# A change to a kernel

A Trainium2 kernel in raw Bass for eight cores. Each change is traced through the code before it is run; then its result is given, and at the end why.

## The inputs

From the reference program:

~~~python
D_MODEL = 1024
BATCH = 16
SEQ = 2048
DEPTH = 1
D_FF = 2816
N_HEADS = 8
QK_NOPE_DIM = 64
QK_ROPE_DIM = 32
QK_HEAD_DIM = QK_NOPE_DIM + QK_ROPE_DIM
V_HEAD_DIM = 64
Q_LORA_RANK = 384
KV_LORA_RANK = 256
CONV_DIM = 1024
CONV_WIDTH = 3
ROPE_THETA = 10000.0
Q_BLOCK = 128
NORM_EPS = 1e-6
ATTN_OUT_DIM = N_HEADS * V_HEAD_DIM
N_BRANCHES = 2
IN_SIZES = (Q_LORA_RANK, KV_LORA_RANK, QK_ROPE_DIM, CONV_DIM, CONV_DIM, CONV_DIM, D_MODEL, D_MODEL)
IN_DIM = sum(IN_SIZES)
IN_SPLITS = tuple(int(s) for s in np.cumsum(IN_SIZES)[:-1])
kernel_name = "hybrid_mla_shortconv_macaron_block"
def setup_inputs(seed: int = 0) -> dict:
    key = jax.random.key(seed)
    ks = jax.random.split(key, 32)
    def w(k, shape, fan_in):
        return jax.random.normal(k, shape, jnp.float32) * fan_in ** -0.5
    def gain(k, n):
        return 1.0 + 0.02 * jax.random.normal(k, (n,), jnp.float32)
    positions = jnp.broadcast_to(jnp.arange(SEQ, dtype=jnp.int32)[None, :], (BATCH, SEQ))
    return {
        "x": jax.random.normal(ks[0], (BATCH, SEQ, D_MODEL), jnp.float32),
        "positions": positions,
        "ffn1_norm": gain(ks[1], D_MODEL),
        "ffn1_w_gate": w(ks[2], (D_MODEL, D_FF), D_MODEL),
        "ffn1_w_up": w(ks[3], (D_MODEL, D_FF), D_MODEL),
        "ffn1_w_down": w(ks[4], (D_FF, D_MODEL), D_FF),
        "mix_norm": gain(ks[5], D_MODEL),
        "w_in": w(ks[6], (D_MODEL, IN_DIM), D_MODEL),
        "gate_bias": 0.01 * jax.random.normal(ks[7], (N_BRANCHES * D_MODEL,), jnp.float32),
        "q_a_norm": gain(ks[8], Q_LORA_RANK),
        "w_uq": w(ks[9], (Q_LORA_RANK, N_HEADS * QK_HEAD_DIM), Q_LORA_RANK),
        "kv_a_norm": gain(ks[10], KV_LORA_RANK),
        "w_uk": w(ks[11], (KV_LORA_RANK, N_HEADS * QK_NOPE_DIM), KV_LORA_RANK),
        "w_uv": w(ks[12], (KV_LORA_RANK, N_HEADS * V_HEAD_DIM), KV_LORA_RANK),
        "q_head_norm": gain(ks[13], QK_HEAD_DIM),
        "k_head_norm": gain(ks[14], QK_HEAD_DIM),
        "w_proj_attn": w(ks[15], (ATTN_OUT_DIM, D_MODEL), ATTN_OUT_DIM),
        "conv_w": w(ks[16], (CONV_WIDTH, CONV_DIM), CONV_WIDTH),
        "w_proj_conv": w(ks[17], (CONV_DIM, D_MODEL), CONV_DIM),
        "w_out": w(ks[18], (D_MODEL, D_MODEL), D_MODEL),
        "ffn2_norm": gain(ks[19], D_MODEL),
        "ffn2_w_gate": w(ks[20], (D_MODEL, D_FF), D_MODEL),
        "ffn2_w_up": w(ks[21], (D_MODEL, D_FF), D_MODEL),
        "ffn2_w_down": w(ks[22], (D_FF, D_MODEL), D_FF),
    }
~~~

## The kernel

This version passes the check below. Parts that the changes do not touch are left out, as marked.

~~~python
import math
import numpy as np
import concourse.bass as bass
import concourse.mybir as mybir
from concourse.bass_utils import run_bass_kernel_spmd
F32 = mybir.dt.float32
BF16 = mybir.dt.bfloat16
I32 = mybir.dt.int32
AF = mybir.ActivationFunctionType
ALU = mybir.AluOpType
AX = mybir.AxisListType
NCORES = 8
S = 2048
D = 1024
DFF = 2816
NH = 8
DQK = 96
QL = 384
KVL = 256
TOK = 4096
G = 512
TPG = G // 128
NG = TOK // G
GPS = S // G
NTILE = TOK // 128
NFC = DFF // 128
EPS = 1e-6
NSLOT = 4
SLOTF = 5632
SM_SHIFT = math.sqrt(96.0)
KR = [(0, 4), (4, 11), (11, 22)]
NDELAY = 2
P_G1, P_GM, P_G2 = 0, 8, 16
P_GQ, P_GKV = 24, 27
P_GQH, P_GKH = 29, 125
P_GB = 221
P_CW = 237
P_INVF = 261
P_ID = 277
P_TRI = 405
P_GQC = 533
P_GKC = 534
NPAR = 535
class Dep:
    __slots__ = ("name", "w", "r", "excl")
    def __init__(self, name="", excl=False):
        self.name = name
        self.w = {}
        self.r = {}
        self.excl = excl
class Eng:
    def __init__(self, name):
        self.name = name
        self.sem = None
        self.count = 0
        self.ops = []
        self.known = {}
class FW:
    def __init__(self, nc):
        self.nc = nc
        self.sems = {}
        self.E = {k: Eng(k) for k in ("pe", "act", "dve", "pool", "sp")}
        for k, e in self.E.items():
            if k != "sp":
                e.sem = self.new_sem("e_" + k)
        self.dma_vals = {}
        self.nwaits = 0
        self.nops = 0
    def new_sem(self, name):
        self.sems[name] = self.nc.alloc_semaphore(name)
        return name
    def new_dma_sem(self, name):
        k = self.new_sem("d_" + name)
        self.dma_vals[k] = 0
        return k
    def _collect(self, eng, reads, writes):
        deps = {}
        def add(semk, val):
            if deps.get(semk, 0) < val:
                deps[semk] = val
# ... lines 81 to 99 left out
    def _emit_waits(self, eng, deps):
        for semk, val in deps.items():
            if eng.known.get(semk, 0) >= val:
                continue
            for e2 in self.E.values():
                if e2.sem == semk:
                    assert val <= e2.count, f"wait on unsignaled event {semk} {val}>{e2.count}"
            eng.known[semk] = val
            h = self.sems[semk]
            eng.ops.append(lambda e, h=h, val=val: e.wait_ge(h, val))
            self.nwaits += 1
    @staticmethod
    def _flat(lst):
        out = []
        for d in lst:
            if isinstance(d, (list, tuple)):
                out.extend(FW._flat(d))
            else:
                out.append(d)
        return out
    def op(self, engname, fn, reads=(), writes=(), signal=True):
        eng = self.E[engname]
        reads = self._flat(reads)
        writes = self._flat(writes)
        self._emit_waits(eng, self._collect(eng, reads, writes))
        self.nops += 1
        if signal:
            eng.count += 1
            val = eng.count
            h = self.sems[eng.sem]
            eng.ops.append(lambda e, fn=fn, h=h: fn(e).then_inc(h, 1))
        else:
            val = eng.count + 1
            eng.ops.append(lambda e, fn=fn: fn(e))
        ev = (val, eng.name)
        for d in writes:
            d.w = {eng.sem: ev}
            d.r = {}
        for d in reads:
            if any(d is w_ for w_ in writes):
                continue
            d.r[eng.sem] = ev
        return ev
    def dma(self, issuer, semk, fns, reads=(), writes=()):
        eng = self.E[issuer]
        reads = self._flat(reads)
        writes = self._flat(writes)
        self._emit_waits(eng, self._collect(eng, reads, writes))
        h = self.sems[semk]
        for fn in fns:
            self.dma_vals[semk] += 16
            eng.ops.append(lambda e, fn=fn, h=h: fn(e).then_inc(h, 16))
        ev = (self.dma_vals[semk], "dma:" + semk)
        for d in writes:
            d.w = {semk: ev}
            d.r = {}
        for d in reads:
            if any(d is w_ for w_ in writes):
                continue
            d.r[semk] = ev
        return ev
    def wait(self, engname, reads):
        eng = self.E[engname]
        self._emit_waits(eng, self._collect(eng, self._flat(reads), ()))
    def final_wait(self, engname, semks):
        eng = self.E[engname]
        for semk in semks:
            h = self.sems[semk]
            v = self.dma_vals[semk]
            if v > 0:
                eng.ops.append(lambda e, h=h, v=v: e.wait_ge(h, v))
    def replay(self):
        with self.nc.Block() as block:
            @block.tensor
            def _(e):
                for f in self.E["pe"].ops:
                    f(e)
            @block.scalar
            def _(e):
                for f in self.E["act"].ops:
                    f(e)
            @block.vector
            def _(e):
                for f in self.E["dve"].ops:
                    f(e)
            @block.gpsimd
            def _(e):
                for f in self.E["pool"].ops:
                    f(e)
            @block.sync
            def _(e):
                for f in self.E["sp"].ops:
                    f(e)
FFN_GU = 2 * 8 * 128
FFN_D = NFC * 128
RING = 14336
UQKV = 3 * 768 + 2 * 1024
NWS = 16
def piece_sizes():
# ... lines 199 to 212 left out
    return sz
def stage_order(ng):
    st = [("f1", 0)]
    if ng > 1:
        st.append(("f1", 1))
    for g in range(ng):
        st.append(("mx", g))
        if g >= 1 and g + 1 < ng:
            st.append(("f1", g + 1))
        st.append(("f2", g))
    return st
def pack_weights(inp):
    f32 = np.float32
    def kt(w):
        K, N = w.shape
        return w.reshape(K // 128, 128, N).transpose(1, 0, 2)
# ... lines 229 to 266 left out
    def col(v, n):
        return np.asarray(v, f32).reshape(n, 128).T
# ... lines 269 to 288 left out
def build_program(ng=NG, order=None):
# ... lines 290 to 298 left out
    WTOT = o
    x_d = nc.dram_tensor("x", [NG, 128, 8, G], F32, kind="ExternalInput").ap()
    pos_d = nc.dram_tensor("pos", [128, NTILE], I32, kind="ExternalInput").ap()
    par_d = nc.dram_tensor("par", [128, NPAR], F32, kind="ExternalInput").ap()
    ws_d = nc.dram_tensor("ws", [128, WTOT], F32, kind="ExternalInput").ap()
    out_d = nc.dram_tensor("out", [NG, 128, 8, G], F32, kind="ExternalOutput").ap()
    fw = FW(nc)
# ... lines 306 to 317 left out
    cosT = sb("cosT", [128, NTILE, 16], F32)
    d_sin, d_cos = Dep("sin"), Dep("cos")
# ... lines 320 to 327 left out
    hTb = [sb(f"hT{i}", [128, 8, G], BF16) for i in range(2)]
    d_hTb = [[Dep(f"hT{i}_{c}") for c in range(8)] for i in range(2)]
    actT = sb("actT", [128, NFC, G], BF16)
    d_act = [Dep(f"act{c}") for c in range(NFC)]
    KT = sb("KT", [128, NH, S], BF16)
    d_KT = [Dep(f"KT{t}") for t in range(S // 128)]
    Vc = sb("Vc", [128, S // 128, NH, 65], BF16)
    d_V = [Dep(f"V{t}") for t in range(S // 128)]
    QT = sb("QT", [128, NH, G], BF16)
# ... lines 337 to 387 left out
    def act_view(c0, nch, dtype, n):
        ap = actT[:, c0:c0 + nch, :].rearrange("p a b -> p (a b)")
        if dtype == F32:
            ap = ap.bitcast(F32)
        return ap[:, 0:n], [d_act[c] for c in range(c0, c0 + nch)]
    conv_f = convT[:].rearrange("p a b -> p (a b)")
    SQ = conv_f[:, 0:3072].bitcast(F32).rearrange("p (h d) -> p h d", h=16)
# ... lines 395 to 414 left out
    xcs = [units[0][0], units[1][0]]
    d_xcs = [units[0][1], units[1][1]]
# ... lines 417 to 439 left out
    banks = [nc.alloc_psum_tensor(f"bank{i}", [128, 512], F32) for i in range(8)]
    d_bank = [Dep(f"bank{i}", excl=True) for i in range(8)]
    ALLB = tuple(range(8))
    def psum(pool=ALLB):
        i = pools.get(pool, 0)
        pools[pool] = i + 1
        i = pool[i % len(pool)]
        return banks[i], d_bank[i]
    def bview(bank):
        return bank[:].bitcast(BF16).rearrange("p (a b) -> p a b", a=8)
# ... lines 450 to 452 left out
    s_xout = [[fw.new_dma_sem(f"xout{i}_{c}") for c in range(8)] for i in range(2)]
    ws = {"next": 0, "use": 0, "head": 0, "live": [], "old": [], "held": []}
    wdep = {}
    def w_fill(limit=None):
        while ws["next"] < (len(order) if limit is None else limit):
            i = ws["next"]
            F = sizes[order[i]]
# ... lines 460 to 481 left out
    def w_release(i):
        for e in ws["live"]:
            if e[2] == i:
                ws["live"].remove(e)
                ws["old"].append(e)
                return
# ... lines 488 to 503 left out
    def rsqrt_small(dst, d_dst, src, d_src, n, mul):
        ra = n_ra[:, 0:n]
        op("act", lambda e: e.activation(out=ra, in_=src, func=AF.Ln, scale=mul, bias=epsT[:]),
           reads=[d_src, d_epsT], writes=[d_nra])
        op("act", lambda e: e.activation(out=dst, in_=ra, func=AF.Exp, scale=-0.5), reads=[d_nra], writes=[d_dst])
    def norm_sq(xb, c, ai=0):
        dst, d_dst = (accs[ai], d_accs[ai]) if c == 0 else (sqb[c % 2], d_sq[c % 2])
        op("act", lambda e: e.activation(out=dst[:], in_=xres[xb][:, c, :], func=AF.Square),
           reads=[d_x[xb][c]], writes=[d_dst])
    def norm_add(c, ai=0):
        acc, d_acc = accs[ai], d_accs[ai]
        b = c % 2
        op("dve", lambda e: e.tensor_tensor(out=acc[:], in0=acc[:], in1=sqb[b][:], op=ALU.add),
           reads=[d_acc, d_sq[b]], writes=[d_acc])
    def norm_stat(xb, c, ai=0):
        norm_sq(xb, c, ai)
        if c > 0:
            norm_add(c, ai)
    def gain_only(xb, hb, gcol, c, eng, d_g):
        g_ = par[:, gcol + c:gcol + c + 1]
        if eng == "act":
            op("act", lambda e: e.activation(out=hTb[hb][:, c, :], in_=xres[xb][:, c, :], func=AF.Copy, scale=g_),
               reads=[d_x[xb][c], d_g], writes=[d_hTb[hb][c]])
        else:
            op("dve", lambda e: e.tensor_scalar(out=hTb[hb][:, c, :], in0=xres[xb][:, c, :], scalar1=g_, scalar2=None, op0=ALU.mult),
               reads=[d_x[xb][c], d_g], writes=[d_hTb[hb][c]])
    def ln_table():
        op("act", lambda e: e.activation(out=n_ra[:, 0:1], in_=epsT[:], func=AF.Ln), reads=[d_epsT], writes=[d_nra])
    def rms_of(pb, dpb):
        op("act", lambda e: e.activation(out=rbc[:], in_=pb[:], func=AF.Ln, bias=epsT[:]),
           reads=[dpb, d_epsT], writes=[d_rbc])
        op("act", lambda e: e.activation(out=rbc[:], in_=rbc[:], func=AF.Exp, scale=-0.5),
           reads=[d_rbc], writes=[d_rbc])
    def norm_direct(pb, dpb):
        op("pe", lambda e: e.matmul(pb[:], lhsT=onesD[:], rhs=accs[0][:], start=True, stop=False),
           reads=[d_ones, d_accs[0]], writes=[dpb], signal=False)
        op("pe", lambda e: e.matmul(pb[:], lhsT=onesD[:], rhs=sqb[1][:], start=False, stop=True),
           reads=[d_ones, d_sq[1]], writes=[dpb])
        rms_of(pb, dpb)
    def norm_finish(pool):
        pb, dpb = psum(pool)
        for i in range(3):
            op("pe", lambda e, i=i: e.matmul(pb[:], lhsT=onesB[:], rhs=acc3[i], start=(i == 0), stop=(i == 2)),
               reads=[d_onesB, d_acc3[i]], writes=[dpb], signal=(i == 2))
        rms_of(pb, dpb)
    def norm_split(ai=0, parts=None):
        acc, d_acc = accs[ai], d_accs[ai]
        p3, d3 = (acc3, d_acc3) if parts is None else parts
        op("dve", lambda e: e.tensor_copy(out=p3[0], in_=acc[:]), reads=[d_acc], writes=[d3[0]])
        op("dve", lambda e: e.tensor_tensor(out=acc[:], in0=acc[:], in1=p3[0], op=ALU.subtract),
           reads=[d_acc, d3[0]], writes=[d_acc])
        op("dve", lambda e: e.tensor_copy(out=p3[1], in_=acc[:]), reads=[d_acc], writes=[d3[1]])
        op("dve", lambda e: e.tensor_tensor(out=p3[2], in0=acc[:], in1=p3[1], op=ALU.subtract),
           reads=[d_acc, d3[1]], writes=[d3[2]])
    if ng > 1:
        hTb.append(KT[:, :, S - G:S])
        d_hTb.append([[Dep(f"hT2_{c}"), d_KT[12:16]] for c in range(8)])
    hN = KT[:, :, S // 2:S // 2 + G]
    d_hN = [Dep(f"hN{c}") for c in range(8)]
    d_KTn = d_KT[8:12]
    def norm_apply(xb, hb, gcol, c):
        dst, d_dst = (hN, [d_hN[c]] + (d_KTn if c == 0 else [])) if hb is None else (hTb[hb], [d_hTb[hb][c]])
        op("dve", lambda e: e.scalar_tensor_tensor(out=dst[:, c, :], in0=xres[xb][:, c, :],
                                                    scalar=par[:, gcol + c:gcol + c + 1], in1=rbc[:],
                                                    op0=ALU.mult, op1=ALU.mult),
           reads=[d_x[xb][c], d_rbc, d_par], writes=d_dst)
    FB, AB = (0, 1, 2, 3), (4, 5, 6, 7)
    def ffn(xb, hb, f, sched, stats_after=False, tail_store=None, cold=None):
        hT, d_hT = hTb[hb], d_hTb[hb]
        def gu_mm(parts, ks, h_, d_h, last=()):
            for k in ks:
                for (a_, wv, dw, pb, dpb) in parts:
                    op("pe", lambda e, k=k, a_=a_, wv=wv, pb=pb: e.matmul(pb[:], lhsT=wv[:, a_, k, :], rhs=h_[:, k, :],
                                                                          start=(k == 0), stop=(k == 7)),
                       reads=[dw, d_h[k], last if k == 7 else ()], writes=[dpb], signal=(k == 7))
        def gu_ev(c, bg, dbg, bu, dbu):
            b = c % 2
            op("act", lambda e: e.activation(out=sg[b][:], in_=bg[:], func=AF.Silu), reads=[dbg], writes=[d_sg[b]])
            op("dve", lambda e: e.tensor_tensor(out=actT[:, c, :], in0=sg[b][:], in1=bu[:], op=ALU.mult),
               reads=[d_sg[b], dbu], writes=[d_act[c]])
            for t in sched.get(c, ()):
                t()
        def scaled_ev(c, part, bg, dbg, bu, dbu):
            b = c % 2
            if part != 1:
                op("dve", lambda e: e.tensor_tensor(out=sg[b][:], in0=bg[:], in1=rbc[:], op=ALU.mult),
                   reads=[dbg, d_rbc], writes=[d_sg[b]])
                op("act", lambda e: e.activation(out=sg[b][:], in_=sg[b][:], func=AF.Silu), reads=[d_sg[b]], writes=[d_sg[b]])
                op("dve", lambda e: e.tensor_tensor(out=sqb[b][:], in0=bu[:], in1=rbc[:], op=ALU.mult),
                   reads=[dbu, d_rbc], writes=[d_sq[b]])
            if part != 0:
                op("dve", lambda e: e.tensor_tensor(out=actT[:, c, :], in0=sg[b][:], in1=sqb[b][:], op=ALU.mult),
                   reads=[d_sg[b], d_sq[b]], writes=[d_act[c]])
        def parts_of(c, bks=None, keep=()):
            wt, dw = w_get(f"{f}gu{c}", keep=keep)
            wv = wt.rearrange("p (a k m) -> p a k m", a=2, k=8)
            return [(a_, wv, dw) + (psum(FB) if bks is None else (banks[bks[a_]], d_bank[bks[a_]])) for a_ in range(2)]
        c0 = 0
        if cold is not None:
            gcol, ksplit = cold
            ps = [parts_of(0, (1, 2)), parts_of(1, (3, 4), keep=(f"{f}gu0",))]
            if ksplit == 8:
# ... lines 606 to 608 left out
                gu_mm(ps[1], range(4, 8), hT, d_hT)
            else:
                gu_mm(ps[0] + ps[1], range(ksplit), hT, d_hT)
                norm_direct(banks[7], d_bank[7])
# ... lines 613 to 618 left out
            for c in range(8):
                norm_apply(xb, None, gcol, c)
            scaled_ev(0, 1, *(ps[0][0][3:] + ps[0][1][3:]))
            for c in range(1, 4):
                scaled_ev(c, 2, *(ps[c][0][3:] + ps[c][1][3:]))
            for c in range(4):
                for t in sched.get(c, ()):
                    t()
            hT, d_hT = hN, d_hN
            pools[FB] = 1
            c0 = 4
        for c in range(c0, NFC):
            p = parts_of(c)
            gu_mm(p[0:1], range(8), hT, d_hT)
            gu_mm(p[1:2], range(8), hT, d_hT, d_KTn if cold is not None and c == NFC - 1 else ())
            gu_ev(c, *(p[0][3:] + p[1][3:]))
        for c in range(8):
# ... lines 636 to 638 left out
            for kc in range(NFC):
                op("pe", lambda e, kc=kc, wv=wv, ab=ab: e.matmul(ab[:], lhsT=wv[:, kc, :], rhs=actT[:, kc, :],
                                                                 start=(kc == 0), stop=(kc == NFC - 1)),
                   reads=[dw, d_act[kc]], writes=[dab], signal=(kc == NFC - 1))
            op("dve", lambda e, c=c, ab=ab: e.scalar_tensor_tensor(
                out=xres[xb][:, c, :], in0=ab[:], scalar=0.5, in1=xres[xb][:, c, :], op0=ALU.mult, op1=ALU.add),
# ... lines 645 to 647 left out
            if tail_store is not None:
                tail_store(c)
            for t in sched.get(NFC + c, ()):
                t()
        for n in sorted(sched):
            if n >= NFC + 8:
                for t in sched[n]:
                    t()
    def latents(hb, g):
        gi = g % GPS
        tile0 = g * TPG
        hT, d_hT = hTb[hb], d_hTb[hb]
        ST = {}
        def lat_pe(j):
# ... lines 662 to 664 left out
            for k in range(8):
                op("pe", lambda e, k=k: e.matmul(pl[:], lhsT=wv[:, k, :], rhs=hT[:, k, :], start=(k == 0), stop=(k == 7)),
                   reads=[dw, d_hT[k]], writes=[dpl], signal=(k == 7))
            ai = 0 if j < 3 else 1
            first = j in (0, 3)
            b = j % 2
            dst, d_dst = (accs[ai], d_accs[ai]) if first else (sqb[b], d_sq[b])
            op("act", lambda e: e.activation(out=dst[:], in_=pl[:], func=AF.Square,
                                              scale=math.sqrt(float(KVL) / QL) if j < 3 else 1.0),
               reads=[dpl], writes=[d_dst])
            op("act", lambda e: e.activation(out=lt5[:, j, :], in_=pl[:], func=AF.Copy, scale=par[:, P_GQ + j:P_GQ + j + 1]),
               reads=[dpl, d_par], writes=[d_lt5[j]])
            if not first:
                op("dve", lambda e: e.tensor_tensor(out=accs[ai][:], in0=accs[ai][:], in1=sqb[b][:], op=ALU.add),
                   reads=[d_accs[ai], d_sq[b]], writes=[d_accs[ai]])
        def lat_stat():
            ps, dps = psum((6,))
            ST["ss"] = (ps, dps)
            for n in range(8):
                p3, d3 = (acc3, d_acc3) if n < 4 else (acc3k, d_acc3k)
                tt = n % 4
                for i in range(3):
                    op("pe", lambda e, n=n, i=i, p3=p3, tt=tt: e.matmul(ps[:, n:n + 1], lhsT=p3[i][:, tt * 128:(tt + 1) * 128],
                                                                        rhs=onecB[:], start=(n == 0 and i == 0), stop=(n == 7 and i == 2),
                                                                        skip_group_check=True),
                       reads=[d3[i], d_onecB], writes=[dps], signal=(n == 7 and i == 2))
        def kr_pe():
            wt, dw = w_get("kr")
            wv = wt.rearrange("p (k m) -> p k m", k=8)
            pl, dpl = psum((7,))
            for tt in range(TPG):
                for k in range(8):
                    op("pe", lambda e, k=k, tt=tt: e.matmul(pl[:, tt * 32:(tt + 1) * 32], lhsT=hT[:, k, tt * 128:(tt + 1) * 128],
                                                            rhs=wv[:, k, :], start=(k == 0), stop=(k == 7)),
                       reads=[dw, d_hT[k]], writes=[dpl], signal=(tt == TPG - 1 and k == 7))
            op("dve", lambda e: e.tensor_copy(out=krf[:], in_=pl[:, 0:128].rearrange("p (t d) -> p t d", t=TPG)),
               reads=[dpl], writes=[d_krf])
        def lat_fin():
            ps, dps = ST["ss"]
            rsqrt_small(rl[:, 0:8], d_rl, ps[:, 0:8], dps, 8, 1.0 / KVL)
            b4 = [128, TPG, 32]
            kb_ = rt[0].rearrange("p (t d) -> p t d", t=TPG)
            op("dve", lambda e: e.tensor_tensor(out=kb_, in0=krf[:], in1=par[:, None, P_GKH + 64:P_GKH + 96].broadcast_to(b4),
                                                 op=ALU.mult), reads=[d_krf, d_par], writes=d_rt[0])
            cs, sn = cosT[:, tile0:tile0 + TPG, :], sinT[:, tile0:tile0 + TPG, :]
            tm = [rt[1][:, i * 64:(i + 1) * 64].rearrange("p (t d) -> p t d", t=TPG) for i in range(2)]
            tm += [rt[2][:, i * 64:(i + 1) * 64].rearrange("p (t d) -> p t d", t=TPG) for i in range(2)]
            rope(kbr[:, :, 0:16], kbr[:, :, 16:32], kb_[:, :, 0:16], kb_[:, :, 16:32], cs, sn, tm,
                 [d_rt[1], d_rt[1], d_rt[2], d_rt[2]], [d_rt[0], d_cos, d_sin], [d_kbr])
        def t_mm(tt):
            tsl = slice(tt * 128, (tt + 1) * 128)
            st = gi * TPG + tt
            pk, dpk = psum(AB)
            pq0, dpq0 = psum(AB)
            pq1, dpq1 = psum(AB)
            pv, dpv = psum(AB)
            for j in range(2):
                op("pe", lambda e, j=j: e.matmul(pk[:], lhsT=lt5[:, 3 + j, tsl], rhs=wkv[:, j, 0:512],
# ... lines 723 to 733 left out
            rq, rk = rl[:, tt:tt + 1], rl[:, 4 + tt:5 + tt]
            op("act", lambda e: e.activation(out=SQ[:, 8:16, 64:96], in_=krf[:, tt, None, :].broadcast_to([128, NH, 32]),
                                              func=AF.Square), reads=[d_krf], writes=[d_SQ])
            op("act", lambda e: e.activation(out=SQ[:, 8:16, 0:64], in_=pk[:].rearrange("p (h d) -> p h d", h=NH),
                                              func=AF.Square, scale=rk), reads=[dpk, d_rl], writes=[d_SQ])
            for (pq, dpq, o) in ((pq0, dpq0, 0), (pq1, dpq1, 4)):
                op("act", lambda e, pq=pq, o=o: e.activation(out=SQ[:, o:o + 4, :],
                                                             in_=pq[:, 0:384].rearrange("p (h d) -> p h d", h=4),
                                                             func=AF.Square, scale=rq), reads=[dpq, d_rl], writes=[d_SQ])
            op("act", lambda e: e.activation(out=Vc[:, st, :, 0:64], in_=pv[:].rearrange("p (h d) -> p h d", h=NH),
                                              func=AF.Copy, scale=rk), reads=[dpv, d_rl], writes=[d_V[st]])
            ST[tt] = (pk, dpk, pq0, dpq0, pq1, dpq1)
        def t_stat(tt):
            op("dve", lambda e: e.tensor_reduce(out=ssh[:, 0:16], in_=SQ[:], axis=AX.X, op=ALU.add), reads=[d_SQ], writes=[d_ssh])
            rsqrt_small(rh[:, 0:16], d_rh, ssh[:, 0:16], d_ssh, 16, 1.0 / DQK)
        def t_q(tt):
# ... lines 750 to 760 left out
            op("dve", lambda e: e.tensor_tensor(out=qr_t[:], in0=qr_t[:],
                                                 in1=par[:, None, P_GQH + 64:P_GQH + 96].broadcast_to([128, NH, 32]), op=ALU.mult),
               reads=[d_qr, d_par], writes=[d_qr])
            cosb = cosT[:, gt_, None, :].broadcast_to([128, NH, 16])
            sinb = sinT[:, gt_, None, :].broadcast_to([128, NH, 16])
            rope(qf[:, :, 64:80], qf[:, :, 80:96], qr_t[:, :, 0:16], qr_t[:, :, 16:32], cosb, sinb,
                 [t.rearrange("p (h d) -> p h d", h=NH) for t in rt], d_rt, [d_qr, d_cos, d_sin], [d_qf])
        def t_k(tt):
            pk, dpk, pq0, dpq0, pq1, dpq1 = ST.pop(tt)
# ... lines 770 to 780 left out
        def t_tr(tt):
            st = gi * TPG + tt
            tsl = slice(tt * 128, (tt + 1) * 128)
            tq, d_tq = psum(AB)
            tk, d_tk = psum(AB)
            tqv, tkv = bview(tq), bview(tk)
            for h in range(NH):
# ... lines 788 to 792 left out
            op("dve", lambda e: e.tensor_scalar(out=QT[0:96, :, tsl], in0=tqv[0:96, :, :],
                                                 scalar1=par[0:96, P_GQC:P_GQC + 1], scalar2=None, op0=ALU.mult),
               reads=[d_tq, d_par], writes=[d_QT[tt]])
            op("act", lambda e: e.activation(out=KT[0:96, :, st * 128:(st + 1) * 128], in_=tkv[0:96, :, :], func=AF.Copy,
                                              scale=par[0:96, P_GKC:P_GKC + 1]),
               reads=[d_tk, d_par], writes=[d_KT[st]])
        return lat_pe, lat_stat, kr_pe, lat_fin, t_mm, t_stat, t_q, t_k, t_tr
    def latent_sched(xb, hb, g, norm):
        lat_pe, lat_stat, kr_pe, lat_fin, t_mm, t_stat, t_q, t_k, t_tr = latents(hb, g)
        L = lambda f, *a: (lambda: f(*a))
        sc = {4: [L(lat_pe, 0), L(lat_pe, 1)],
              5: [L(lat_pe, 2), L(lat_pe, 3)],
              6: [L(lat_pe, 4), L(kr_pe), L(norm_split, 0)],
              7: [L(norm_split, 1, (acc3k, d_acc3k))],
              8: [lat_stat, lat_fin]}
        if norm:
            sc[0] = [L(norm_split, 1)]
            sc[1] = [L(norm_finish, (4, 5))]
            sc[2] = [L(norm_apply, xb, hb, P_GM, c) for c in range(5)]
            sc[3] = [L(norm_apply, xb, hb, P_GM, c) for c in range(5, 8)]
        for tt in range(TPG):
            s0 = 9 + 5 * tt
            for i, f in ((0, t_mm), (1, t_stat), (2, t_q), (3, t_k)):
                sc.setdefault(s0 + i, []).append(L(f, tt))
            sc.setdefault(s0 + 5, []).append(L(t_tr, tt))
        return sc
    def rope(dst1, dst2, t1, t2, cosb, sinb, tmp, d_tmp, reads, writes, eng="dve"):
        a, b_, c_, d_ = tmp
        da, db, dc, dd = d_tmp
        op(eng, lambda e: e.tensor_tensor(out=a, in0=t1, in1=cosb, op=ALU.mult), reads=reads, writes=[da])
        op(eng, lambda e: e.tensor_tensor(out=b_, in0=t2, in1=sinb, op=ALU.mult), reads=reads, writes=[db])
        op(eng, lambda e: e.tensor_tensor(out=c_, in0=t1, in1=sinb, op=ALU.mult), reads=reads, writes=[dc])
        op(eng, lambda e: e.tensor_tensor(out=d_, in0=t2, in1=cosb, op=ALU.mult), reads=reads, writes=[dd])
        op(eng, lambda e: e.tensor_tensor(out=dst1, in0=a, in1=b_, op=ALU.subtract), reads=[da, db], writes=writes)
        op(eng, lambda e: e.tensor_tensor(out=dst2, in0=c_, in1=d_, op=ALU.add), reads=[dc, dd], writes=writes)
    SB_, OB_, CB_ = (0, 1, 2), (3, 4), (5, 6, 7)
    def mixer(xb, hb, g, side_m4):
        gi = g % GPS
        hT, d_hT = hTb[hb], d_hTb[hb]
        dq = []
        def conv_stream():
            for u in range(24):
                c, i_ = u // 3, u % 3
                b = c % 2
                if i_ == 0:
                    wt, dw = w_get(f"conv{c}")
                    wv = wt.rearrange("p (k i m) -> p k i m", k=8, i=3)
                    cb = []
                if i_ == 1:
                    while dq:
                        dq.pop(0)()
                cb.append(psum(CB_))
                pb_, dpb_ = cb[i_]
                wi = (0, 2, 1)[i_]
                for k in range(8):
                    op("pe", lambda e, k=k, wv=wv, pb_=pb_, wi=wi: e.matmul(pb_[:], lhsT=wv[:, k, wi, :], rhs=hT[:, k, :],
                                                                           start=(k == 0), stop=(k == 7)),
                       reads=[dw, d_hT[k]], writes=[dpb_], signal=(k == 7))
                    if k == 7 and i_ == 0:
                        op("dve", lambda e, b=b, pb_=pb_: e.tensor_copy(out=xcs[b][:], in_=pb_[:]), reads=[dpb_], writes=[d_xcs[b]])
                    elif k == 7 and i_ == 1:
                        conv_gate(c, b, cb)
                    elif k == 7 and i_ == 2:
                        dq.append(lambda c=c, b=b, pb_=pb_, dpb_=dpb_: op("dve", lambda e: e.tensor_tensor(
                            out=convT[:, c, :], in0=pb_[:], in1=zb[b][:], op=ALU.mult), reads=[dpb_, d_zb[b]], writes=[d_conv[c]]))
                    yield
        def conv_gate(c, b, cb):
            pg, dpg = cb[1]
            cw0 = P_CW + c * 3
            if gi == 0:
                op("dve", lambda e: e.memset(ub[b][:, 0:2], 0.0), writes=[d_ub[b]])
            else:
                op("dve", lambda e: e.tensor_copy(out=ub[b][:, 0:2], in_=carry[:, c, :]), reads=[d_carry[c]], writes=[d_ub[b]])
            op("dve", lambda e: e.tensor_tensor(out=ub[b][:, 2:514], in0=pg[:], in1=xcs[b][:], op=ALU.mult),
               reads=[dpg, d_xcs[b]], writes=[d_ub[b]])
            dq.append(lambda: op("dve", lambda e: e.tensor_copy(out=carry[:, c, :], in_=ub[b][:, 512:514]),
                                 reads=[d_ub[b]], writes=[d_carry[c]]))
            dq.append(lambda: op("dve", lambda e: e.tensor_scalar(out=zb[b][:], in0=ub[b][:, 0:512],
                                                                   scalar1=par[:, cw0:cw0 + 1], scalar2=None, op0=ALU.mult),
                                 reads=[d_ub[b], d_par], writes=[d_zb[b]]))
            for k_ in (1, 2):
                dq.append(lambda k_=k_: op("dve", lambda e: e.scalar_tensor_tensor(
                    out=zb[b][:], in0=ub[b][:, k_:k_ + 512], scalar=par[:, cw0 + k_:cw0 + k_ + 1], in1=zb[b][:],
                    op0=ALU.mult, op1=ALU.add), reads=[d_ub[b], d_par, d_zb[b]], writes=[d_zb[b]]))
        qb = gi
        nkt = 4 * qb + 4
        sc = 1.0 / math.sqrt(DQK)
        steps = [(h, kt) for h in range(NH) for kt in range(nkt)]
        st_state = {}
        def emit_S(si):
            h, kt = steps[si]
            jmin = max(0, kt - 4 * qb)
            c0 = jmin * 128
            n = 512 - c0
            ps, dps = psum(SB_)
            op("pe", lambda e: e.matmul(ps[:, 0:n], lhsT=KT[0:96, h, kt * 128:(kt + 1) * 128], rhs=QT[0:96, h, c0:512],
                                        start=True, stop=True),
               reads=[d_KT[kt]] + d_QT[jmin:], writes=[dps])
            pb = si % 4
            op("act", lambda e: e.activation(out=pt[pb][:, 0:n], in_=ps[:, 0:n], func=AF.Exp, scale=sc, bias=negM[:]),
               reads=[dps, d_negM], writes=[d_pt[pb]])
            if kt >= 4 * qb:
                op("dve", lambda e: e.tensor_tensor(out=pt[pb][:, 0:128], in0=pt[pb][:, 0:128], in1=trib[:], op=ALU.mult),
                   reads=[d_pt[pb], d_tri], writes=[d_pt[pb]])
            st_state[si] = (pb, jmin)
        LOOK = 3
        nxt = 0
        i_ = pools.get(AB, 0)
        free = [AB[(i_ + n) % 4] for n in range(2)]
        pools[CB_] = [n for n in range(3) if CB_[n] in free][0]
        conv = conv_stream()
        cm = 0
        ns = len(steps)
        for si, (h, kt) in enumerate(steps):
            if si == 0:
# ... lines 908 to 912 left out
                nxt = 3
            while cm < 192 and (cm < 12 or cm * (ns - 3) < si * 192):
                next(conv)
                cm += 1
            while nxt < ns and nxt <= si + LOOK:
                emit_S(nxt)
                nxt += 1
            for _ in range(1 if ns >= 64 else 2):
                if dq:
                    dq.pop(0)()
# ... lines 923 to 926 left out
            for j in range(jmin, 4):
                last = (kt == 4 * qb + j)
                op("pe", lambda e, j=j, jmin=jmin, pb=pb, kt=kt, h=h, Ov=Ov, last=last: e.matmul(
                    Ov[:, j, :], lhsT=pt[pb][:, (j - jmin) * 128:(j - jmin + 1) * 128], rhs=Vc[:, kt, h, :],
                    start=(kt == 0 and j == 0), stop=last, skip_group_check=True),
                   reads=[d_pt[pb], d_V[kt]], writes=[dOb], signal=(j == 3))
            if kt == nkt - 1:
# ... lines 934 to 941 left out
        def attn_tr():
            for j in range(TPG):
                tb_, d_tb = psum(ALLB)
                tv = bview(tb_)
                for fc in range(4):
                    op("pe", lambda e, j=j, fc=fc, tv=tv: e.transpose(out=tv[:, fc, :], in_=attn_tok[:, j, fc * 128:(fc + 1) * 128],
                                                                     identity=identb[:]),
                       reads=[d_atok[j], d_id], writes=[d_tb], signal=(fc == 3))
                op("act", lambda e, j=j, tv=tv: e.activation(out=attnT[:, :, j * 128:(j + 1) * 128], in_=tv[:, 0:4, :], func=AF.Copy),
                   reads=[d_tb], writes=[d_attnT[j]])
        pools[ALLB] = 0
        for c in range(8):
# ... lines 954 to 959 left out
            for k in range(8):
                op("pe", lambda e, k=k, wv=wv, pga=pga: e.matmul(pga[:], lhsT=wv[:, 12 + k, :], rhs=hT[:, k, :],
                                                                 start=(k == 0), stop=(k == 7)),
                   reads=[dw, d_hT[k]], writes=[dpga], signal=(k == 7))
            op("act", lambda e, b=b, c=c, pga=pga: e.activation(out=sa[b][:], in_=pga[:], func=AF.Sigmoid,
                                                                 bias=par[:, P_GB + c:P_GB + c + 1]),
               reads=[dpga, d_par], writes=[d_sa[b]])
# ... lines 967 to 970 left out
            if c == 0:
                attn_tr()
            op("act", lambda e, b=b, c=c, pgb=pgb: e.activation(out=sbb[b][:], in_=pgb[:], func=AF.Sigmoid,
                                                                 bias=par[:, P_GB + 8 + c:P_GB + 9 + c]),
               reads=[dpgb, d_par], writes=[d_sbb[b]])
# ... lines 976 to 980 left out
            for k in range(4):
                op("pe", lambda e, k=k, wv=wv, pya=pya: e.matmul(pya[:], lhsT=wv[:, 8 + k, :], rhs=attnT[:, k, :],
                                                                 start=(k == 0), stop=(k == 3)),
                   reads=[dw] + d_attnT, writes=[dpya], signal=(k == 3))
            op("dve", lambda e, b=b, pyb=pyb: e.tensor_tensor(out=m2[b][:], in0=pyb[:], in1=sbb[b][:], op=ALU.mult),
               reads=[dpyb, d_sbb[b]], writes=[d_m2[b]])
            op("dve", lambda e, b=b, pya=pya: e.tensor_tensor(out=m1[b][:], in0=pya[:], in1=sa[b][:], op=ALU.mult),
               reads=[dpya, d_sa[b]], writes=[d_m1[b]])
            op("dve", lambda e, b=b, c=c: e.tensor_tensor(out=mrgT[:, c, :], in0=m1[b][:], in1=m2[b][:], op=ALU.add),
               reads=[d_m1[b], d_m2[b]], writes=[d_mrg[c]] + (d_QT if c == 0 else []))
            for t in side_m4.get(c, ()):
                t()
        def wo_mm(c, ks, wv, dw, po, dpo):
            for k in ks:
                op("pe", lambda e, k=k: e.matmul(po[:], lhsT=wv[:, k, :], rhs=mrgT[:, k, :], start=(k == 0), stop=(k == 7)),
                   reads=[dw, d_mrg[k]] + (d_QT if c == 7 and k == 7 else []), writes=[dpo], signal=(k == 7))
        def wo_ev(c, po, dpo):
            op("dve", lambda e: e.tensor_tensor(out=xres[xb][:, c, :], in0=po[:], in1=xres[xb][:, c, :], op=ALU.add),
               reads=[dpo, d_x[xb][c]], writes=[d_x[xb][c]])
            for t in side_m4.get(8 + c, ()):
                t()
        WB = (4, 5, 6, 7, 0, 1, 6, 0)
        first = []
        for c in range(3):
            wt, dw = w_get(f"wo{c}", keep=("wo0", "wo1"))
            first.append((c, wt.rearrange("p (k m) -> p k m", k=8), dw, banks[WB[c]], d_bank[WB[c]]))
        for (c, wv, dw, po, dpo) in first:
            wo_mm(c, range(7), wv, dw, po, dpo)
        for (c, wv, dw, po, dpo) in first:
            wo_mm(c, (7,), wv, dw, po, dpo)
            wo_ev(c, po, dpo)
        for c in range(3, 8):
            wt, dw = w_get(f"wo{c}")
            wv = wt.rearrange("p (k m) -> p k m", k=8)
            po, dpo = banks[WB[c]], d_bank[WB[c]]
            wo_mm(c, range(8), wv, dw, po, dpo)
            wo_ev(c, po, dpo)
        pools[FB] = 1
    def load_x(g, c):
        xb = g % 2
        fw.dma("sp", s_xin[xb][c], [lambda e: e.dma_start(out=xres[xb][:, c, :], in_=x_d[g, :, c, :])], writes=[d_x[xb][c]])
    def store_x(g, c):
        xb = g % 2
        fw.dma("sp", s_xout[xb][c], [lambda e: e.dma_start(out=out_d[g, :, c, :], in_=xres[xb][:, c, :])], reads=[d_x[xb][c]])
    s_parg = fw.new_dma_sem("parg")
    load_x(0, 0)
    fw.dma("sp", s_parg, [lambda e: e.dma_start(out=par[:, 0:P_GQH], in_=par_d[:, 0:P_GQH])], writes=[d_parg])
    for c in range(1, 8):
        load_x(0, c)
    fw.dma("sp", s_set, [lambda e: e.dma_start(out=par[:, P_GQH:NPAR], in_=par_d[:, P_GQH:NPAR]),
                         lambda e: e.dma_start(out=pos_t[:], in_=pos_d[:, :])], writes=[d_par[0], d_pos])
    op("dve", lambda e: e.memset(hTb[1][:, 0, :], 0.0), writes=[d_hTb[1][0]])
    op("dve", lambda e: e.memset(epsT[:], EPS), writes=[d_epsT])
    op("dve", lambda e: e.memset(onesD[:], 1.0 / D), writes=[d_ones])
    op("dve", lambda e: e.memset(onesB[:], 1.0 / D), writes=[d_onesB])
    op("dve", lambda e: e.memset(onecB[:], 1.0), writes=[d_onecB])
    op("dve", lambda e: e.memset(Vc[:, :, :, 64:65], 1.0), writes=d_V)
    for i in range(20):
        op("pe", lambda e: e.matmul(banks[7][:], lhsT=hTb[1][:, 0, 0:128], rhs=hTb[1][:, 0, :], start=True, stop=True),
           reads=[d_hTb[1][0]], writes=[d_bank[7]])
    if not recording:
        w_fill(1)
        fw.wait("pool", [d_x[0][2]])
        w_fill(2)
        fw.wait("pool", [d_x[0][6]])
        w_fill()
    ln_table()
    for c in range(8):
        gain_only(0, 0, P_G1, c, "dve" if c % 2 else "act", d_parg)
        norm_sq(0, c)
        if 1 < c:
            norm_add(c - 1)
    op("dve", lambda e: e.tensor_copy(out=identb[:], in_=par[:, P_ID:P_ID + 128]), reads=[d_par], writes=[d_id])
    op("dve", lambda e: e.tensor_copy(out=trib[:], in_=par[:, P_TRI:P_TRI + 128]), reads=[d_par], writes=[d_tri])
    op("dve", lambda e: e.memset(negM[:], -SM_SHIFT), writes=[d_negM])
    op("dve", lambda e: e.tensor_copy(out=posf[:], in_=pos_t[:]), reads=[d_pos], writes=[d_posf])
    TWO_PI = 2.0 * math.pi
    C1 = 6.28125
    C2 = TWO_PI - C1
    def angles():
        op("dve", lambda e: e.tensor_tensor(out=tA[:], in0=posf[:, :, None].broadcast_to([128, NTILE, 16]),
                                             in1=par[:, None, P_INVF:P_INVF + 16].broadcast_to([128, NTILE, 16]), op=ALU.mult),
           reads=[d_posf, d_par], writes=d_tA)
    def reduce_angle(shift):
        op("dve", lambda e: e.tensor_scalar(out=tB[:], in0=tA[:], scalar1=shift, scalar2=None, op0=ALU.add),
           reads=d_tA, writes=d_tB)
        op("dve", lambda e: e.tensor_scalar(out=tI[:], in0=tB[:], scalar1=1.0 / TWO_PI, scalar2=None, op0=ALU.mult),
           reads=d_tB, writes=d_tI)
        op("dve", lambda e: e.tensor_copy(out=tC[:], in_=tI[:]), reads=d_tI, writes=d_tC)
        op("dve", lambda e: e.scalar_tensor_tensor(out=tB[:], in0=tC[:], scalar=-C1, in1=tB[:], op0=ALU.mult, op1=ALU.add),
           reads=[d_tC, d_tB], writes=d_tB)
        op("dve", lambda e: e.scalar_tensor_tensor(out=tB[:], in0=tC[:], scalar=-C2, in1=tB[:], op0=ALU.mult, op1=ALU.add),
           reads=[d_tC, d_tB], writes=d_tB)
        op("dve", lambda e: e.tensor_scalar(out=tB[:], in0=tB[:], scalar1=-3.1415925, scalar2=3.1415925, op0=ALU.max, op1=ALU.min),
           reads=d_tB, writes=d_tB)
    def sine(dst, d_dst):
        op("act", lambda e: e.activation(out=dst[:], in_=tB[:], func=AF.Sin), reads=d_tB, writes=[d_dst])
    def load_uqkv():
        fw.dma("pool", s_uq, [lambda e: e.dma_start(out=uqkv[:], in_=ws_d[:, offs["uqkv"]:offs["uqkv"] + UQKV])],
               writes=[d_uqkv])
    def merged(*ds):
        out = {}
        for d in ds:
            for k, v in d.items():
                out.setdefault(k, []).extend(v)
        return out
    L = lambda f, *a: (lambda: f(*a))
    stages = stage_order(ng)
    hb_of = {st: i % 2 for i, st in enumerate(stages)}
    if ng > 1:
        hb_of[("mx", 1)] = 2
    def plain_norm(xb, hb, gcol, stats):
        sc = {}
        n = 0
        if stats:
            for c in range(8):
                sc[c // 2] = sc.get(c // 2, []) + [L(norm_stat, xb, c)]
            n = 4
        sc[n] = sc.get(n, []) + [norm_split]
        sc[n + 1] = [L(norm_finish, AB)]
        for c in range(8):
            sc[n + 2 + c // 2] = sc.get(n + 2 + c // 2, []) + [L(norm_apply, xb, hb, gcol, c)]
        return sc
    for i, (kind, g) in enumerate(stages):
        xb = g % 2
        hb = hb_of[(kind, g)]
        nk, ng_ = stages[i + 1] if i + 1 < len(stages) else (None, None)
        if nk is not None:
            nhb = hb_of[(nk, ng_)]
        if kind == "mx":
            if nk == "f1":
                sm_ = plain_norm(ng_ % 2, nhb, P_G1, True)
            else:
                sm_ = {}
                for c in range(8):
                    sm_[8 + c] = [L(gain_only, xb, nhb, P_G2, c, "act", d_par), L(norm_sq, xb, c)]
                    if c > 1:
                        sm_[8 + c].append(L(norm_add, c - 1))
                sm_[15].append(ln_table)
                if g + 1 < ng:
                    sm_[0] = [L(norm_split, 1)]
                    sm_[1] = [L(norm_finish, AB)]
                    for c in range(8):
                        sm_.setdefault(2 + c // 2, []).append(L(norm_apply, (g + 1) % 2, 2, P_GM, c))
            mixer(xb, hb, g, sm_)
            continue
        if nk == "mx" and kind == "f1" and ng_ == g:
            sched = {}
        elif nk == "mx":
            sched = latent_sched(ng_ % 2, nhb, ng_, stages[i - 1] != ("mx", g))
        elif nk == "f2":
            sched = plain_norm(ng_ % 2, nhb, P_G2, True)
        elif nk == "f1":
            sched = plain_norm(ng_ % 2, nhb, P_G1, True)
        else:
            sched = {}
        cold = (P_G1, 8) if i == 0 else (P_G2, 4) if kind == "f2" and stages[i - 1] == ("mx", g) else None
        if i == 0:
            if ng > 1:
                nsched = {10 + n: t for n, t in sched.items()}
                for c in range(8):
                    def lx(c=c):
                        fw.wait("sp", [d_act[1 + c]])
                        load_x(1, c)
                    nsched[1 + c] = nsched.get(1 + c, []) + [lx]
                sched = nsched
            for n, t in ((8, angles), (9, L(reduce_angle, 0.0)), (11, L(sine, sinT, d_sin)),
                         (12, L(reduce_angle, 0.5 * math.pi)), (14, L(sine, cosT, d_cos)), (12, load_uqkv)):
                sched[n] = sched.get(n, []) + [t]
        if kind == "f1":
            ffn(xb, hb, "f1", sched, stats_after=True, cold=cold)
        else:
            def tail(c, g=g):
                store_x(g, c)
                if c == 7 and g + 2 < ng:
                    for c_ in range(8):
                        load_x(g + 2, c_)
            ffn(xb, hb, "f2", sched, tail_store=tail, cold=cold)
    if recording:
        return order
    fw.final_wait("sp", [s for l in s_xout for s in l])
    assert ws["use"] == len(order)
    fw.replay()
    return nc, WTOT, fw
_CACHE = {}
def kernel(**inputs):
    x = np.asarray(inputs["x"], np.float32)
    positions = np.asarray(inputs["positions"], np.int32)
    if "nc" not in _CACHE:
        _CACHE["nc"] = build_program(order=build_program())
    nc, WTOT, fw = _CACHE["nc"]
    ws = pack_weights(inputs)
    assert ws.shape == (128, WTOT), (ws.shape, WTOT)
    par = pack_params(inputs)
    in_maps = []
    for c in range(NCORES):
        xc = x[2 * c:2 * c + 2].reshape(NG, G, 8, 128).transpose(0, 3, 2, 1)
        pc = np.ascontiguousarray(positions[2 * c:2 * c + 2].reshape(NTILE, 128).T)
        in_maps.append({"x": np.ascontiguousarray(xc), "pos": pc, "par": par, "ws": ws})
    res = run_bass_kernel_spmd(nc, in_maps, core_ids=list(range(NCORES)))
    out = np.stack([np.asarray(r["out"], np.float32).transpose(0, 3, 2, 1).reshape(2, S, D) for r in res.results], axis=0)
    return out.reshape(16, S, D)
~~~

## The check

Each version is built for the chip and then run in the instruction-level simulator with its race detector on. The run must end, and the outputs must be finite and agree with the reference within bounds. A version can fail by a data race, a semaphore race, a deadlock, NaN or inf, wrong values, a read of memory that it has not written, or a refusal by the build. The simulator fills memory that was never written with NaN and refuses most reads of bytes that still belong to an earlier tile.

## Change 1, to the kernel above

~~~diff
--- before.py
+++ after.py
@@ -849,7 +849,11 @@
                                                                            start=(k == 0), stop=(k == 7)),
                        reads=[dw, d_hT[k]], writes=[dpb_], signal=(k == 7))
                     if k == 7 and i_ == 0:
-                        op("dve", lambda e, b=b, pb_=pb_: e.tensor_copy(out=xcs[b][:], in_=pb_[:]), reads=[dpb_], writes=[d_xcs[b]])
+                        if gi <= 1:
+                            op("act", lambda e, b=b, pb_=pb_: e.activation(out=xcs[b][:], in_=pb_[:], func=AF.Copy),
+                               reads=[dpb_], writes=[d_xcs[b]])
+                        else:
+                            op("dve", lambda e, b=b, pb_=pb_: e.tensor_copy(out=xcs[b][:], in_=pb_[:]), reads=[dpb_], writes=[d_xcs[b]])
                     elif k == 7 and i_ == 1:
                         conv_gate(c, b, cb)
                     elif k == 7 and i_ == 2:
@@ -1023,6 +1027,7 @@
         xb = g % 2
         fw.dma("sp", s_xout[xb][c], [lambda e: e.dma_start(out=out_d[g, :, c, :], in_=xres[xb][:, c, :])], reads=[d_x[xb][c]])
     s_parg = fw.new_dma_sem("parg")
+    s_tr = fw.new_dma_sem("tr")
     load_x(0, 0)
     fw.dma("sp", s_parg, [lambda e: e.dma_start(out=par[:, 0:P_GQH], in_=par_d[:, 0:P_GQH])], writes=[d_parg])
     for c in range(1, 8):
@@ -1089,7 +1094,7 @@
     hb_of = {st: i % 2 for i, st in enumerate(stages)}
     if ng > 1:
         hb_of[("mx", 1)] = 2
-    def plain_norm(xb, hb, gcol, stats):
+    def plain_norm(xb, hb, gcol, stats, pool=AB):
         sc = {}
         n = 0
         if stats:
@@ -1097,7 +1102,7 @@
                 sc[c // 2] = sc.get(c // 2, []) + [L(norm_stat, xb, c)]
             n = 4
         sc[n] = sc.get(n, []) + [norm_split]
-        sc[n + 1] = [L(norm_finish, AB)]
+        sc[n + 1] = [L(norm_finish, pool)]
         for c in range(8):
             sc[n + 2 + c // 2] = sc.get(n + 2 + c // 2, []) + [L(norm_apply, xb, hb, gcol, c)]
         return sc
@@ -1109,7 +1114,7 @@
             nhb = hb_of[(nk, ng_)]
         if kind == "mx":
             if nk == "f1":
-                sm_ = plain_norm(ng_ % 2, nhb, P_G1, True)
+                sm_ = plain_norm(ng_ % 2, nhb, P_G1, True, (0,))
             else:
                 sm_ = {}
                 for c in range(8):
@@ -1119,7 +1124,7 @@
                 sm_[15].append(ln_table)
                 if g + 1 < ng:
                     sm_[0] = [L(norm_split, 1)]
-                    sm_[1] = [L(norm_finish, AB)]
+                    sm_[1] = [L(norm_finish, (0,))]
                     for c in range(8):
                         sm_.setdefault(2 + c // 2, []).append(L(norm_apply, (g + 1) % 2, 2, P_GM, c))
             mixer(xb, hb, g, sm_)
@@ -1137,28 +1142,33 @@
         cold = (P_G1, 8) if i == 0 else (P_G2, 4) if kind == "f2" and stages[i - 1] == ("mx", g) else None
         if i == 0:
             if ng > 1:
-                nsched = {10 + n: t for n, t in sched.items()}
+                nsched = {16 + n: t for n, t in sched.items()}
                 for c in range(8):
                     def lx(c=c):
-                        fw.wait("sp", [d_act[1 + c]])
+                        fw.wait("sp", [d_act[4 + 3 * c // 2]])
                         load_x(1, c)
-                    nsched[1 + c] = nsched.get(1 + c, []) + [lx]
+                    nsched[4 + 3 * c // 2] = nsched.get(4 + 3 * c // 2, []) + [lx]
                 sched = nsched
             for n, t in ((8, angles), (9, L(reduce_angle, 0.0)), (11, L(sine, sinT, d_sin)),
-                         (12, L(reduce_angle, 0.5 * math.pi)), (14, L(sine, cosT, d_cos)), (12, load_uqkv)):
+                         (12, L(reduce_angle, 0.5 * math.pi)), (14, L(sine, cosT, d_cos)), (26, load_uqkv)):
                 sched[n] = sched.get(n, []) + [t]
         if kind == "f1":
             ffn(xb, hb, "f1", sched, stats_after=True, cold=cold)
         else:
             def tail(c, g=g):
                 store_x(g, c)
+                if g == ng - 1 and c == 3:
+                    for i in range(16):
+                        fw.dma("sp", s_tr, [lambda e, i=i: e.dma_start_transpose(out=KT[:, i // 2, (i % 2) * 128:(i % 2) * 128 + 128],
+                                                                                 in_=hTb[0][:, 0, 128:256])],
+                               reads=[d_hTb[0][0]] if i == 0 else [], writes=d_KT if i == 0 else [])
                 if c == 7 and g + 2 < ng:
                     for c_ in range(8):
                         load_x(g + 2, c_)
             ffn(xb, hb, "f2", sched, tail_store=tail, cold=cold)
     if recording:
         return order
-    fw.final_wait("sp", [s for l in s_xout for s in l])
+    fw.final_wait("sp", [s for l in s_xout for s in l] + [s_tr])
     assert ws["use"] == len(order)
     fw.replay()
     return nc, WTOT, fw
~~~

### Trace

1. The hunks, in order.
 - `conv_stream`: for `gi <= 1` the copy of a conv bank into `xcs[b]` moves from VectorE to ScalarE.
 - `s_tr`: one new DMA semaphore.
 - `plain_norm`: gains `pool=AB`, passed to `norm_finish`.
 - Mixer side schedules: both `norm_finish` calls now take pool `(0,)`, which is bank 0.
 - Stage 0: the norm schedule shifts by 16 instead of 10. The `load_x(1, c)` slots become `4 + 3 * c // 2`, and `load_uqkv` moves from slot 12 to 26.
 - `tail`: for the last group at c == 3, 16 SP transposes go from `hTb[0][:, 0, 128:256]` to `KT[:, i // 2, (i % 2) * 128 ...]`.
 - `final_wait`: adds `s_tr`.

2. `xcs` copy. The ScalarE op has `reads=[dpb_], writes=[d_xcs[b]]`. It is emitted after the k == 7 matmul, which has `signal=(k == 7)`, so its PE wait refers to a counted event.
 - For c=0, u=0, b=0 the bank is `cb[0]`. `conv_gate(0, 0, cb)` at u=1 reads `d_xcs[b]` on VectorE and so waits for ScalarE.
 - At c=2, b=0 again, the new write has the c=0 VectorE read in `d_xcs[0].r`. At c=7, b=1, the same holds for c=5.
 - `Copy` from fp32 PSUM to SBUF is legal on ScalarE, and the Trainium skill's activation page lists copy among the filler functions of every table set, so `Exp` needs no other set.
 - `xcs` is `units[0][0]` and `units[1][0]` with the units' own deps. The definition of `units` is left out. No printed use of those bytes goes under another name without a Dep.

3. Can the ScalarE copy form a cycle with the attention `Exp` ops? It waits on a PE matmul already emitted, and every wait in this framework refers to an event emitted earlier. The assert in `_emit_waits` enforces that for engine semaphores. With every wait pointing backwards in one global order, no cycle can form.

4. Bank 0 in the mixer sides. `norm_finish` emits three matmuls into the bank, then `rms_of` reads it at once, so nothing stays live after the call. Does bank 0 hold someone's live data when it is called?
 - It runs at m4 slot 1 (before an f2) or slot 5 (before an f1: n=4, so 5).
 - `for t in side_m4.get(c, ())` comes after the `m1`, `m2` and `mrgT` ops of that c, so the readers of `pga`, `pgb`, `pya` and `pyb` are already emitted.
 - The matmul has `writes=[dpb]` and waits for the earlier readers of bank 0. The next user waits for the `Ln` read in turn.
 - Allocation lines in that loop are left out, but the printed order consumes all four banks before the side call. The `wo` banks are taken only after the loop.

5. Pool counters. `pools[AB]` now advances one less per mixer. Who depends on its phase?
 - The mixer takes `free` as two consecutive AB banks: {4,5}, {5,6}, {6,7} or {7,4}. Each contains one of `CB_ = (5, 6, 7)`, so `[...][0]` never indexes an empty list.
 - `t_mm` takes four AB banks, which is all of them whatever the phase. `pk`, `pq0` and `pq1` stay live until `t_k` three slots later.
 - `t_tr(tt)` is appended to slot s0+5 before `t_mm(tt+1)`, so its two banks are requested after `t_k` has released the live ones. The phase changes nothing there.
 - The down projection's allocation is left out. If it drew from AB, four held banks would be clobbered for any phase, so the new phase is not what decides it.

6. Stage 0 loads. `4 + 3 * c // 2` parses as 4 + (3c)//2: slots 4, 5, 7, 8, 10, 11, 13, 14 for c = 0..7.
 - Cold start leaves `c0 = 4`, so slots 4 onward run in the main loop, where `gu_ev(c)` writes `d_act[c]` before its tasks. `fw.wait("sp", [d_act[4 + 3 * c // 2]])` thus refers to an emitted event.
 - The wait and the slot use the same expression.

7. Stage 0 norm. `plain_norm` keys 0..9 become 16..25.
 - The first `norm_stat(1, 0)` is at slot 16. The last load is at slot 14, so each read of `xres[1]` follows its load's emission and waits on `d_x`.
 - Split is at 20, finish at 21 and applies at 22..25, which are the down slots NFC+0..NFC+3. Slots up to 29 exist.
 - Stage 1 reads `hTb[1]` only after that. `hTb[1]` chunk 0's warm-up readers on PE are covered by `d_hTb[1][0]`.
 - `rbc`, `accs` and `sqb` were last used by the cold chunks under their deps. Does `acc3` at slot 20 share bytes with `actT`? Its definition is left out, and no printed line places it there.

8. Angles and `load_uqkv`. Angle tasks remain at 8, 9, 11, 12 and 14. The weight load at slot 26 writes `d_uqkv`. The first printed consumer is `t_mm(0)` in stage 1's `latent_sched`, slot 9, so it is emitted later. The Pool queue waits there only on past events.

9. Tail transposes. Stage list length is 24. `("f2", 7)` has i=23 and hb=1, and `("mx", 7)` has i=22 and hb=0. `hTb[0][0]` therefore holds mx 7's input, written by `norm_apply`, and the last stage has an empty schedule, so nothing rewrites it.
 - DMA i=0 waits for all of `d_KT` and for the writer of `d_hTb[0][0]`. DMAs 1..15 carry no deps, but they sit behind those waits on SP.
 - Destinations are heads 0..7, columns 0..255, each [128,128] and disjoint. `hN` uses columns 1024..1535 and `hTb[2]` columns 1536..2047, so neither overlaps. Attention's `d_KT[0]` and `d_KT[1]` readers have `signal=True`.
 - No KT access follows at c = 4..7, so the event value 16 stored for i=0 is never used as an early wait.

10. Transpose legality. The dtype is bf16, the partition count 128, and offsets are multiples of 256 bytes within a row. The Trainium skill's DMA page requires HWDGE, an SBUF destination and a 2-byte dtype, and calls two transposing streams corrupting. All 16 come from SP, one stream, and no other transpose DMA is printed. Source and destination are different tensors. The builder's acceptance of `dma_start_transpose` with an SBUF source is not shown.

11. `s_tr` reaches 16 × 16 = 256. The only wait is `final_wait` at `dma_vals`, 256, the full total, so no partial count is met by mixed increments. The loop variable `i` inside `tail` is local and leaves the stage index intact.

12. Weighing. No printed line gives a fault. The riskiest new access is the unlisted DMAs 1..15 into `KT`. It is closed by the in-order SP waits taken at i=0 with `writes=d_KT`, plus the final wait for 256. Residual doubt lies in hidden aliases around slot 20 and in the builder's transpose rules. The forecast is a pass.

Verdict before the run: it passes the check (chance of passing: 81 in 100).

### Result

The version passed the check. It also gave the right result on a Trainium2 chip.

## Why change 1 passed

A near version failed with a semaphore race:

~~~text
SemaphoreRace: SP (I-32857) waits for semaphore $155 d_tr >= 16, which can be met by SP (I-32853) (incremented it to 16) and also by SP (I-32856) (incremented it to 32): on hardware the wait may pass after either.
~~~

From that version to this one:

~~~diff
--- before.py
+++ after.py
@@ -1162,5 +1162,5 @@
                         fw.dma("sp", s_tr, [lambda e, i=i: e.dma_start_transpose(out=KT[:, i // 2, (i % 2) * 128:(i % 2) * 128 + 128],
                                                                                  in_=hTb[0][:, 0, 128:256])],
-                               reads=[d_hTb[0][0]], writes=[d_KT[i % 2]])
+                               reads=[d_hTb[0][0]] if i == 0 else [], writes=d_KT if i == 0 else [])
                 if c == 7 and g + 2 < ng:
                     for c_ in range(8):
~~~

The easiest place to break is the burst of 16 transposes in `tail`, all incrementing `s_tr`. `FW.dma` adds 16 per DMA and stores the running value in the Dep of each written buffer.

In the near version every DMA declared `writes=[d_KT[i % 2]]`. The i=0 DMA left value 16 in `d_KT[0]`, and i=1 left 32 in `d_KT[1]`. Then i=2 wrote `d_KT[0]` again and had to wait for 16 with the i=1 DMA already issued. The message shows this wait, `d_tr >= 16`, which the increment to 16 or the one to 32 can meet. `FW.dma` raises the count by 16 per DMA, so those two are i=0 and i=1, and i=2 is the first DMA whose written Dep, `d_KT[0]`, holds 16. The Trainium skill states the rule: with two DMAs in flight on one semaphore, an intermediate count does not tell which has landed.

Here only i=0 has Deps: `reads=[d_hTb[0][0]] if i == 0 else [], writes=d_KT if i == 0 else []`. It takes every wait on earlier `KT` users and on the source's writer before SP issues anything. DMAs 1 to 15 follow on SP without a wait on `s_tr`. They need none among themselves: heads `i // 2` and columns `(i % 2) * 128` are disjoint. No later printed op touches `KT`. The only wait on `s_tr` is `final_wait`, for 16 × 16 = 256, the full total.

The trace in hindsight. The forecast was right. Step 9 decided it, with step 11: the stored value 16 is "never used as an early wait", and the sole wait is for 256.

Two statements in step 5 are false. "`pools[AB]` now advances one less per mixer" holds for seven of eight: the mixer of group 7 has no `norm_finish` call. "four held banks would be clobbered" should be three, `pk`, `pq0` and `pq1`; `pv` is read within `t_mm` and is not kept in `ST`. The conclusion does not depend on either.

The bank choice for the down projection, the definitions of `units` and `acc3`, and `_collect` rested on left-out lines. The pass settles the builder's acceptance of an SBUF source for `dma_start_transpose` and the hidden-alias doubt for this check's run; the chip run gave the right result too.

To carry over. When several DMAs on one semaphore are issued back to back, check whether a tracked buffer repeats among them, since its stored intermediate count becomes a wait that a neighbour's increment can also meet, when that neighbour is issued before the wait and is not ordered after the increments that the wait counted. Check too that the waits taken once at the first DMA cover every byte of the rest.
